# A change to a kernel

A Trainium2 kernel in raw Bass. Each change is traced through the code before it is run; then its result is given, and at the end why.

## The inputs

From the reference program:

~~~python
D_MODEL = 1024
BATCH = 1
SEQ = 512
DEPTH = 2
N_MIXERS = 2
RMS_EPS = 1e-6
NEG_INF = -1e30
A_HEADS = 16
A_KV_HEADS = 4
A_HEAD_DIM = D_MODEL // A_HEADS
A_WINDOW = 128
A_BLOCK = 128
A_IN = (A_HEADS + 2 * A_KV_HEADS) * A_HEAD_DIM
B_HEADS = 8
B_HEAD_DIM = D_MODEL // B_HEADS
B_CONV = 4
B_CHUNK = 64
B_IN = 4 * D_MODEL + 4 * B_HEADS
N_GROUPS = 4
EXPERTS_PER_GROUP = 8
N_EXPERTS = N_GROUPS * EXPERTS_PER_GROUP
TOP_K = 2
D_EXPERT = D_MODEL // 4
kernel_name = "hybrid_swa_gdn_hmoe_encoder"
_drawn_inputs = setup_inputs
def setup_inputs(seed: int = 0) -> dict:
    key = jax.random.key(seed)
    ks = jax.random.split(key, 24)
    n_a = (DEPTH + 1) // 2
    n_b = DEPTH // 2
    f32 = jnp.float32
    def nrm(k, shape, fan_in):
        return jax.random.normal(k, shape, f32) * fan_in ** -0.5
    def gain(k, shape):
        return 1.0 + 0.02 * jax.random.normal(k, shape, f32)
    dt = jnp.exp(jax.random.uniform(ks[12], (n_b, 2, B_HEADS), f32, math.log(1e-3), math.log(1e-1)))
    return {
        "x": jax.random.normal(ks[0], (BATCH, SEQ, D_MODEL), f32),
        "norm_mix": gain(ks[1], (DEPTH, D_MODEL)),
        "norm_ffn": gain(ks[2], (DEPTH, D_MODEL)),
        "attn_w_in": nrm(ks[3], (n_a, D_MODEL, A_IN), D_MODEL),
        "attn_q_gain": gain(ks[4], (n_a, A_HEAD_DIM)),
        "attn_k_gain": gain(ks[5], (n_a, A_HEAD_DIM)),
        "attn_sink": 0.5 * jax.random.normal(ks[6], (n_a, A_HEADS), f32),
        "attn_w_out": nrm(ks[7], (n_a, A_HEADS * A_HEAD_DIM, D_MODEL), A_HEADS * A_HEAD_DIM),
        "gdn_w_in": nrm(ks[8], (n_b, D_MODEL, B_IN), D_MODEL),
        "gdn_conv": nrm(ks[9], (n_b, B_CONV, 3 * D_MODEL), B_CONV),
        "gdn_a_log": jnp.log(jax.random.uniform(ks[10], (n_b, 2, B_HEADS), f32, 1.0, 16.0)),
        "gdn_dt_bias": dt + jnp.log(-jnp.expm1(-dt)),
        "gdn_o_gain": gain(ks[11], (n_b, B_HEAD_DIM)),
        "gdn_w_out": nrm(ks[13], (n_b, D_MODEL, D_MODEL), D_MODEL),
        "moe_w_group": nrm(ks[14], (DEPTH, D_MODEL, N_GROUPS), D_MODEL),
        "moe_b_group": 0.01 * jax.random.normal(ks[15], (DEPTH, N_GROUPS), f32),
        "moe_w_expert": nrm(ks[16], (DEPTH, D_MODEL, N_EXPERTS), D_MODEL),
        "moe_b_expert": 0.01 * jax.random.normal(ks[17], (DEPTH, N_EXPERTS), f32),
        "moe_w_gate": nrm(ks[18], (DEPTH, N_EXPERTS, D_MODEL, D_EXPERT), D_MODEL),
        "moe_w_up": nrm(ks[19], (DEPTH, N_EXPERTS, D_MODEL, D_EXPERT), D_MODEL),
        "moe_w_down": nrm(ks[20], (DEPTH, N_EXPERTS, D_EXPERT, D_MODEL), D_EXPERT),
    }
def setup_inputs(seed=0):
    import zlib
    import numpy as np
    out = dict(_drawn_inputs(seed))
    spreads = {}
    factors = {'attn_k_gain': 2.669, 'gdn_o_gain': 2.962, 'moe_b_group': 2.872, 'attn_sink': 3.303}
    for name, (base, spread) in spreads.items():
        noise = np.random.default_rng([zlib.crc32(name.encode()), seed]).standard_normal(out[name].shape)
        drawn = base * np.exp(spread * noise) if base else spread * noise
        out[name] = __import__('jax').numpy.asarray(drawn.astype(out[name].dtype))
    for name, factor in factors.items():
        out[name] = (out[name] * factor).astype(out[name].dtype)
    return out
~~~

## The kernel

This version passes the check below. Parts that the changes do not touch are left out, as marked.

~~~python
import numpy as np
import concourse.bass as bass
from concourse import mybir
from concourse.alu_op_type import AluOpType as ALU
from contextlib import ExitStack
F32 = mybir.dt.float32
F32R = mybir.dt.float32r
I32 = mybir.dt.int32
ACT = mybir.ActivationFunctionType
AX = mybir.AxisListType.X
P = 128
D = 1024
SEQ = 512
TT = SEQ // P
KC = D // P
EPS = 1e-6
PANEL = 512
# ... lines 18 to 24 left out
GROUPS, PER_GROUP = 4, 8
EXPERTS = GROUPS * PER_GROUP
F = D // 4
FC = F // P
# ... lines 29 to 36 left out
REPEL = -1e30
def build(nc, ap, out):
    ctx = ExitStack()
    with ctx:
        def sb(name, shape, dt=F32):
            return ctx.enter_context(nc.sbuf_tensor(name, shape, dt))
# ... lines 43 to 52 left out
        ht_r, gain_r, ring_r, arena_r = [sb(n + "_r", shape, F32R) for n, shape in SHARED]
        x = sb("x", [P, TT, D])
        hn = sb("hn", [P, TT, D])
        ident = sb("ident", [P, P])
        upper = sb("upper", [P, P])
        ones = sb("ones", [P, P])
        norm_s = sb("norm_s", [P, 3, TT])
# ... lines 60 to 65 stand in the diff
            view = arena[:, at:at + size]
            if len(shape) == 2:
                view = view.rearrange("p (a b) -> p a b", a=shape[0])
            if len(shape) == 3:
                view = view.rearrange("p (a b c) -> p a b c", a=shape[0], b=shape[1])
            return view
# ... lines 72 to 76 left out
            def take(self, *shape):
                view = cut(self.at, *shape)
                self.at += int(np.prod(shape))
                assert self.at <= 18432, self.at
                return view
# ... lines 82 to 124 left out
        def split_low(eng, n, quarters=range(4)):
            for q in quarters:
                eng.wait_ge(panel_high, 4 * PANELS.index(n) + q + 1)
                c = slice(2 * q, 2 * q + 2)
                eng.tensor_tensor(panel(n, False, True)[:, c, :], panel(n)[:, c, :],
                                  panel(n, True, True)[:, c, :].bitcast(F32),
                                  ALU.subtract).then_inc(panel_low[LOW_BY[n]], 1)
# ... lines 132 to 139 left out
        def split_gained_low(dve, n, quarters=range(4)):
            for q in quarters:
                dve.wait_ge(panel_high, 4 * PANELS.index(n) + q + 1)
                for c in (2 * q, 2 * q + 1):
                    last = dve.scalar_tensor_tensor(out=panel(n, False, True)[:, c, :], in0=panel(n)[:, c, :],
                                                    scalar=o_gain[:, c:c + 1],
                                                    in1=panel(n, True, True)[:, c, :].bitcast(F32),
                                                    op0=ALU.mult, op1=ALU.subtract)
                last.then_inc(panel_low[LOW_BY[n]], 1)
        def split_done(pe, n, c):
# ... lines 150 to 156 stand in the diff
                   ht[:, :, :].rearrange("p c n -> p (c n)"), hn[:, :, :].rearrange("p t n -> p (t n)")]
        spare = sb("spare", [P, DN])
        dn_home = [arena[:, ARENA_SLOT + GU:ARENA_SLOT + SLOT], in_ring(2 * PAIR, DN), spare[:, :],
                   arena[:, 2 * D:2 * D + DN], in_ring(GU, DN), in_ring(GU + DN, DN),
# ... lines 161 to 164 left out
        def gate_up(slot):
            return gu_home[slot].rearrange("p (w c m) -> p w c m", w=2, c=KC)
        def down(slot):
            return dn_home[slot].rearrange("p (m n) -> p m n", m=FC)
        def nth_use(of, l, e):
            return l * of.count(of[e]) + of[:e].count(of[e]) + 1
# ... lines 171 to 183 stand in the diff
            def __init__(self, eng, s):
                self.eng, self.s, self.n, self.base = eng, s, 0, 0
            def mark(self, ins):
# ... lines 187 to 191 left out
            def step(self, ins):
                self.wait(self.mark(ins))
        def square_rows(act, t):
            act.activation(hn[:, t, :], x[:, t, :], ACT.Square,
                           accum_out=norm_s[:, 0, t:t + 1]).then_inc(ln["squared"], 1)
        def norm_root(pool, k, t):
            pool.wait_ge(ln["mean"], TT * k + t + 1)
            pool.tensor_tensor(norm_s[:, 2, t:t + 1], norm_s[:, 1, t:t + 1], mhalf[:, 0:1],
                               ALU.pow).then_inc(ln["root"], 1)
        gains = [gain[:, 0, :], gain[:, 1, :], gain2, gain[:, 0, :]]
        def norm_dve(dve, k, t):
            if t == 0:
                dve.wait_ge(gain_in[k % 2], 16 * (1 + k // 2))
            dve.wait_ge(ln["squared"], TT * k + t + 1)
            dve.tensor_scalar(norm_s[:, 1, t:t + 1], norm_s[:, 0, t:t + 1], 1.0 / D, EPS,
                              ALU.mult, ALU.add).then_inc(ln["mean"], 1)
            dve.wait_ge(ln["root"], TT * k + t + 1)
            dve.scalar_tensor_tensor(out=hn[:, t, :], in0=x[:, t, :], scalar=norm_s[:, 2, t:t + 1],
                                     in1=gains[k], op0=ALU.mult, op1=ALU.mult
                                     ).then_inc(ln["rows"], 1)
        def turn_pe(pe, k, t):
            for half in range(2):
# ... lines 214 to 221 stand in the diff
                for half in range(2):
                    act.wait_ge(tp["turned"], 2 * TT * k + 2 * t + 1 + half)
                    last = act.copy(ht_high(k, half)[:, :, t * P:(t + 1) * P],
                                    bank[4 + (2 * t + half) % 4][:, :].rearrange("p (c n) -> p c n", c=4))
                last.then_inc(tp["act"], 1)
                return
            act.wait_ge(tp["turned"], 2 * TT * k + 2 * t + 1)
            act.copy(ht[:, 0:4, t * P:(t + 1) * P],
                     bank[4 + (2 * t) % 4][:, :].rearrange("p (c n) -> p c n", c=4)
                     ).then_inc(tp["act"], 1)
        def turn_dve(dve, k, t):
            if k in SPLIT:
                dve.wait_ge(tp["act"], TT * k + t + 1)
                for half in range(2):
                    last = dve.tensor_tensor(ht_r[:, 4 * half:4 * half + 4, t * P:(t + 1) * P],
                                             bank[4 + (2 * t + half) % 4][:, :].rearrange("p (c n) -> p c n", c=4),
                                             ht_high(k, half)[:, :, t * P:(t + 1) * P].bitcast(F32), ALU.subtract)
                last.then_inc(tp["dve"], 1)
                return
            dve.wait_ge(tp["turned"], 2 * TT * k + 2 * t + 2)
            dve.tensor_copy(ht[:, 4:8, t * P:(t + 1) * P],
                            bank[4 + (2 * t + 1) % 4][:, :].rearrange("p (c n) -> p c n", c=4)
                            ).then_inc(tp["dve"], 1)
        def turned(eng, k, t):
            eng.wait_ge(tp["act"], TT * k + t + 1)
            eng.wait_ge(tp["dve"], TT * k + t + 1)
        back = sem("back_sum")
        def project_back_pe(pe, k, n, tpk):
            for half in range(2):
                for t in range(TT):
                    u = TT * half + t
                    if not half:
                        turned(pe, tpk, t)
                    else:
                        pe.wait_ge(x_half, 2 * TT * k + u - 3)
# ... lines 257 to 278 stand in the diff
        def route_bank(t):
# ... lines 280 to 286 stand in the diff
                                 router[:, l, c, :], start=c == 0, stop=c == KC - 1)
# ... lines 288 to 319 stand in the diff
        k_raw = al.take(TT, A_KV * A_DH)
        k_two = al.take(TT, A_KV, 2 * A_DH)
        square = cut(17408, 2, PANEL)
        al.at = at_raw
# ... lines 324 to 408 left out
        def turn_qk(pe, m):
# ... lines 410 to 414 left out
            for t in range(TT):
                src = k_two[:, t, m, :] if m < 4 else hn[:, t, (m - 4) * P:(m - 3) * P]
                last = pe.transpose(qk_bank(m)[:, t * P:(t + 1) * P], src, ident[:, :])
            last.then_inc(a["qk_turned"], 1)
        def attention_act(act):
            def evacuate(i, t):
# ... lines 421 to 424 left out
                    if u == 4:
                        act.wait_ge(tp["turned"], 2 * TT)
# ... lines 427 to 431 left out
                    else:
                        act.activation(square[:, u % 2, :], b[:, :], ACT.Square).then_inc(a["squares"], 1)
                        act.copy(hn[:, t, j * PANEL:(j + 1) * PANEL], b[:, :]).then_inc(a["proj_free"], 1)
# ... lines 435 to 624 left out
        ml = Layout()
        xg = ml.take(AHEAD // 2, D)
        ml.at = 4 * D
        at_xgt = ml.at
        xgt = ml.take(RING, KC * SLOTS)
        gated = ml.take(F // 2)
        at_hidden = ml.at
        hidden = ml.take(RING, F // 2)
        hidden_t = ml.take(RING, 2 * SLOTS)
        at_y = ml.at
        y_out = ml.take(RING, HALF)
        y_in = [cut(2 * D * t, 2, D) for t in range(TT)]
        ml.at = 2 * D * TT
        logits = ml.take(TT, GROUPS + EXPERTS)
        oh_g = ml.take(TT, GROUPS)
        oh = ml.take(2, TT, EXPERTS)
        stat = ml.take(16, TT)
        g_exp = ml.take(TT, GROUPS)
        revs = ml.take(EXPERTS)
        base = ml.take(EXPERTS)
        payload = ml.take(TT, 2 * 2)
        listed = ml.take(2, 2, TT)
        slot_no = ml.take(P)
        first_of = ml.take(2)
        rank_f = ml.take(2, TT)
# ... lines 650 to 661 stand in the diff
        idx_st = sb("idx_st", [P, 1, 2], I32)
        most_i = sb("most_i", [P, 1], I32)
# ... lines 664 to 671 stand in the diff
        xg_full = [sem(f"xg_full{i}") for i in range(AHEAD)]
        y_stored = [sem(f"y_stored{i}") for i in range(RING)]
        y_back = x_in
        y_sent = x_in + gate_full[0:TT]
# ... lines 676 to 681 left out
        def moe_constants(pool, l, o):
# ... lines 683 to 707 left out
            last.then_inc(s["pool_c"], 1)
# ... lines 709 to 711 left out
        def moe_pool(pool, l, o):
            for t in range(TT):
                norm_root(pool, 2 * l + 1, t)
                pool.wait_ge(ln["rows"], TT * (2 * l + 1) + t + 1)
                pool.dma_start(h_rows[l][t * P:(t + 1) * P, :], hn[:, t, :]).then_inc(s["stored"], 16)
            pool.wait_ge(s["pool_c"], 1 + l * PER["pool_c"])
            pool.wait_ge(s["idx"], 1 + l * PER["idx"])
            pool.wait_ge(s["stored"], 16 * TT * (l + 1))
            def gather(e):
                if e >= AHEAD:
                    pool.wait_ge(s["turned"], e - AHEAD + 1 + l * PER["turned"])
# ... lines 723 to 726 left out
            def scatter(e):
                pool.wait_ge(s["y_copied"], e + 1 + l * PER["y_copied"])
# ... lines 729 to 738 left out
            def ready():
                pool.dma_start(tables[l].rearrange("(p r) w -> p (r w)", p=P), nobody[:, :]
                               ).then_inc(table_in[l], 16)
                pool.wait_ge(s["pos"], 1 + l * PER["pos"])
# ... lines 743 to 773 left out
        def late_passes(eng, l, ready, one_pass):
            eng.wait_ge(s["most"], 1 + l)
            most = eng.value_load(most_i[0:1, 0:1], min_val=0, max_val=SEQ)
            with eng.If(most > SLOTS):
# ... lines 778 to 782 left out
                with eng.Fori(0, EXPERTS) as e:
                    with eng.Fori(1, PASSES) as j:
                        k = e * (PASSES - 1) + j - 1
                        def after(step=None, dma=None, weights=False):
# ... lines 787 to 793 left out
                            eng.wait_ge(s["most"], 1 + l)
                            eng.wait_ge(late_dma[l] if dma else late_step[l], value)
                        one_pass(e, j, after)
# ... lines 797 to 819 stand in the diff
                    last = pe.transpose(bank[0][:, c * SLOTS:(c + 1) * SLOTS],
                                        rows_of(e)[:, c::KC], ident[at, at])
                return last
            def gate_and_up(i, slot):
                w = gate_up(slot)
                for c in range(KC):
# ... lines 826 to 839 left out
            def turn(e):
                pe.wait_ge(xg_full[e % AHEAD], rows_in(l, e))
                if e:
                    pe.wait_ge(s["xgt"], e + l * PER["xgt"])
                turn_rows(e).then_inc(s["turned"], 1)
            def project_down(e):
                slot = DN_OF[e]
                pe.wait_ge(dn_full[slot], 16 * nth_use(DN_OF, l, e))
                pe.wait_ge(s["hid_t"], e + 1 + l * PER["hid_t"])
                if e:
                    pe.wait_ge(s["y_copied"], e + l * PER["y_copied"])
                down_rows(e % RING, slot).then_inc(s["y_sum"], 1)
            def body(e):
# ... lines 853 to 855 left out
                pe.wait_ge(s["xgt"], e + 1 + l * PER["xgt"])
# ... lines 857 to 861 left out
                pe.wait_ge(s["hidden"], e + 1 + l * PER["hidden"])
                if e:
                    pe.wait_ge(s["hid_t"], e + l * PER["hid_t"])
                pe.transpose(bank[2][:, 0:P], hidden[:, e % RING, :], ident[:, :]).then_inc(s["hid_turned"], 1)
            def late(e, j, after):
# ... lines 867 to 870 left out
                gate_and_up(0, GU_LATE).then_inc(late_step[l], 1)
                after("hidden")
                pe.transpose(bank[2][:, 0:P], hidden[:, 0, :], ident[:, :]).then_inc(late_step[l], 1)
# ... lines 874 to 879 stand in the diff
            late_passes(pe, l, None, late)
        def moe_act(act, l):
            act.wait_ge(s["dve"], 1 + l * PER["dve"])
            act.activation(g_exp, g_exp, ACT.Exp).then_inc(s["exp_g"], 1)
            act.wait_ge(s["dve"], 2 + l * PER["dve"])
            act.activation(stat[:, 6, :], stat[:, 5, :], ACT.Exp).then_inc(s["exp_e"], 1)
            act.wait_ge(s["idx"], 1 + l * PER["idx"])
            def take(e):
                act.wait_ge(s["turned"], e + 1 + l * PER["turned"])
                act.copy(xgt[:, e % RING, :], bank[0][:, :]).then_inc(s["xgt"], 1)
            take(0)
            for e in range(EXPERTS):
                act.wait_ge(s["up"], e + 1 + l * PER["up"])
                if e or l:
                    act.wait_ge(s["hidden"], e + l * PER["hidden"])
# ... lines 895 to 897 left out
            def late(e, j, after):
                after("turned")
                act.copy(xgt[:, 0, :], bank[0][:, :]).then_inc(late_step[l], 1)
# ... lines 901 to 955 stand in the diff
            o.step(last)
            o.step(dve.tensor_reduce(pos_f.rearrange("p k t -> p (k t)"), masked.rearrange("p k t e -> p (k t) e"),
                                     AX, ALU.add))
            o.step(dve.tensor_tensor(pos_f, pos_f, rank_f, ALU.add))
            dve.tensor_copy(pos_i[:, :, :], pos_f).then_inc(s["pos"], 1)
            dve.wait_ge(s["exp_g"], 1 + l * PER["exp_g"])
            dve.wait_ge(s["exp_e"], 1 + l * PER["exp_e"])
            o.step(dve.tensor_reduce(stat[:, 7, :], g_exp, AX, ALU.add))
            o.step(dve.tensor_scalar(stat[:, 8, :], stat[:, 6, :], 1.0, None, ALU.add))
# ... lines 965 to 967 left out
            def take_y(e):
                dve.wait_ge(s["y_sum"], e + 1 + l * PER["y_sum"])
# ... lines 970 to 972 left out
            for e in range(EXPERTS):
                dve.wait_ge(s["silu"], e + 1 + l * PER["silu"])
# ... lines 975 to 978 left out
                dve.wait_ge(s["hid_turned"], e + 1 + l * PER["hid_turned"])
# ... lines 980 to 998 left out
        def combine_second(dve, t):
            dve.scalar_tensor_tensor(out=x[:, t, :], in0=y_in[t][:, 1, :],
                                     scalar=stat[:, 11, t:t + 1], in1=x[:, t, :],
                                     op0=ALU.mult, op1=ALU.add).then_inc(s["combined"], 1)
        def finish_dve(dve, o):
            for k in range(2):
                for t in range(TT):
                    dve.wait_ge(y_sent[TT * k + t], Y_SENT[TT * k + t] + 16)
                    for c in (slice(0, D),) if (k, t) != (1, TT - 1) else (slice(0, HALF), slice(HALF, D)):
# ... lines 1008 to 1010 left out
                        if k:
                            last.then_inc(s["combined"], 1)
                        elif t == TT - 1:
                            o.step(last)
        def send_out(sp):
# ... lines 1016 to 1022 left out
            for t in range(TT):
                halves = (slice(0, D),) if t < TT - 1 else (slice(0, HALF), slice(HALF, D))
                for i, c in enumerate(halves):
                    sp.wait_ge(s["combined"], TT + t + 1 + i)
                    sp.dma_start(out[0, t * P:(t + 1) * P, c], x[:, t, c]).then_inc(const_in, 16)
            sp.wait_ge(const_in, GDN_CONSTS_IN + 16 * (TT + 1))
# ... lines 1029 to 1036 left out
        def rows(w):
# ... lines 1038 to 1066 left out
        conv_l.at = at0
# ... lines 1068 to 1074 left out
        gl.at = MASKS_AT + MASKS * P
# ... lines 1076 to 1111 left out
        def col(name, c, hf, d):
# ... lines 1113 to 1121 left out
        def loads_gdn(sp):
            sp.dma_start(ab_w[:, :, :], rows(ap["gdn_w_in"][0])[:, :, 4 * D:]).then_inc(const_in, 16)
# ... lines 1124 to 1238 left out
        def to_channels_pe(pe, unit):
# ... lines 1240 to 1247 left out
            src = k_tok[:, h] if w else q_tok[:, U % 2]
# ... lines 1249 to 1277 left out
        def inverse_pe(pe, p):
            first = p % 2 == 0
# ... lines 1280 to 1446 left out
        def inverse_act(act, p):
            first = p % 2 == 0
# ... lines 1449 to 1467 left out
        def scan_act(act, hf, n):
            if n:
                for d in range(DIRS):
# ... lines 1471 to 1474 left out
                    for h in range(HH):
                        head = hf * HH + h
                        dst = hn[:, c, head * P:(head + 1) * P] if n == 1 else q_part[d][:, h, :]
# ... lines 1478 to 1535 left out
        def inverse_pool(pool, p):
            first = p % 2 == 0
# ... lines 1538 to 1567 left out
        def scan_pool(pool, hf, n):
# ... lines 1569 to 1580 left out
            if n >= 2:
                pool.wait_ge(g["o2"], 8 * hf + 4)
                for d in range(DIRS):
                    dst = hn[:, chunk(n, d), hf * PANEL:(hf + 1) * PANEL]
# ... lines 1585 to 1614 left out
        def gdn_dve(dve, o):
# ... lines 1616 to 1618 left out
            for hf in range(HALVES):
                for unit in UNITS[12 * hf:12 * hf + 12]:
                    U = unit[0]
                    dve.wait_ge(g["u"], U + 1)
                    for k in (1, 0, 3):
                        to, of = (slice(2 - k, SEQ), slice(0, SEQ - 2 + k)) if k < 2 else (slice(0, SEQ - 1), slice(1, SEQ))
# ... lines 1625 to 1660 left out
            for t in range(TT):
                dve.wait_ge(g["zs"], TT + t + 1)
                dve.tensor_tensor(hn[:, t, :], hn[:, t, :], z_gate[:, t, :], ALU.mult).then_inc(g["ready"], 1)
# ... lines 1664 to 1673 left out
        def tokens_dve(dve, o, unit):
            U, hf, w, h, V = unit
            src = bank[4 + U % 2][:, :].rearrange("p (t n) -> p t n", t=TT)
            if V is None:
                dve.wait_ge(g["ta"], U + 1)
                dve.tensor_copy(v_tok2[:, h], src).then_inc(g["tok"], 1)
# ... lines 1680 to 1709 left out
        def inverse_dve(dve, o, p):
            first = p % 2 == 0
# ... lines 1712 to 1773 left out
        def scan_dve(dve, hf, n):
# ... lines 1775 to 1796 left out
            for d in range(DIRS):
                dst = hn[:, chunk(n, d), hf * PANEL:(hf + 1) * PANEL]
                dve.wait_ge(g["av"], 8 * hf + 2 * n + d + 1)
                if n == 0:
                    dve.tensor_copy(dst, bank[4 * d][:, :]).then_inc(g["o2"], 1)
# ... lines 1802 to 1806 left out
                dve.tensor_tensor(dst, dst, bank[4 * d][:, :], ALU.add).then_inc(g["o2"], 1)
        block = ctx.enter_context(nc.Block())
        def load_panel(sp, n, src, freed=None):
            if freed:
                sp.wait_ge(*freed)
            sp.dma_start(panel(n), src).then_inc(panel_full[n % 2], 16)
        def load_gate_up(sp, l, e, freed):
# ... lines 1814 to 1817 left out
            for at, full, name in ((0, gate_full, "moe_w_gate"), (KC * F, up_full, "moe_w_up")):
                src = ap[name][l].rearrange(part, c=KC)[e]
                sp.dma_start(gu_home[slot][:, at:at + KC * F], src).then_inc(full[slot], 16)
        def load_down(sp, l, e, freed):
            slot, before = DN_OF[e], user_before(DN_OF, e)
            for f in (freed if before is None else [(s["y_sum"], before + 1 + l * PER["y_sum"])]):
# ... lines 1824 to 1826 left out
        def moe_first(sp, l):
            freed = [[(a["heads"], A_HEADS)], [(g["o2"], 16)]][l]
            load_gate_up(sp, l, 0, freed)
# ... lines 1830 to 1836 stand in the diff
            dn_freed = [None, ring_end, [(const_in, CONSTS_IN)], [(s["pool_c"], l + 1)], done, done,
                        [(ln["rows"], TT * (2 * l + 2))]]
            load_down(sp, l, 1, dn_freed[1])
            load_down(sp, l, 2, dn_freed[2])
# ... lines 1841 to 1844 left out
            def late(e, j, after):
                after()
                part = "e (p c) f -> e p (c f)"
                for at, name in ((0, "moe_w_gate"), (KC * F, "moe_w_up")):
                    src = ap[name][l].rearrange(part, c=KC)[bass.ds(e, 1)].squeeze(0)
                    sp.dma_start(gu_home[GU_LATE][:, at:at + KC * F], src).then_inc(late_weights[l], 16)
                src = ap["moe_w_down"][l].rearrange("e (p c) n -> e p c n", c=FC)[bass.ds(e, 1)].squeeze(0)
                sp.dma_start(down(DN_LATE), src).then_inc(late_weights[l], 16)
            late_passes(sp, l, None, late)
        def load_constants(sp):
            sp.dma_start(gain[:, 1, :], ap["norm_ffn"][0:1, :].to_broadcast([P, D])).then_inc(gain_in[1], 16)
            sp.dma_start(sink, ap["attn_sink"].to_broadcast([P, A_HEADS])).then_inc(const_in, 16)
            for w, name in enumerate(("attn_q_gain", "attn_k_gain")):
                for two in range(2):
# ... lines 1859 to 1864 stand in the diff
                              ).then_inc(const_in, 16)
                sp.dma_start(router_b[:, l, GROUPS:], ap["moe_b_expert"][l:l + 1, :].to_broadcast([P, EXPERTS])
                              ).then_inc(const_in, 16)
        @block.sync
        def _(sp):
            for t in range(TT):
                sp.dma_start(x[:, t, :], ap["x"][0, t * P:(t + 1) * P, :]).then_inc(x_in[t], 16)
            for i, j in enumerate(IN_ORDER):
                load_panel(sp, i, rows(ap["attn_w_in"][0])[:, :, j * PANEL:(j + 1) * PANEL],
# ... lines 1874 to 1876 left out
            for j in range(2):
                load_panel(sp, 3 + j, rows(ap["attn_w_out"][0])[:, :, j * PANEL:(j + 1) * PANEL],
                           (a["proj"], 4 * j + 8))
                if j == 0:
                    sp.wait_ge(const_in, CONSTS_IN)
                    loads_gdn(sp)
            sp.wait_ge(a["sums"], 12)
            sp.dma_start(gain2, ap["norm_mix"][1:2, :].to_broadcast([P, D])).then_inc(gain_in[0], 16)
# ... lines 1885 to 1900 left out
            sp.dma_start(gain[:, 0, :], ap["norm_ffn"][1:2, :].to_broadcast([P, D])).then_inc(gain_in[1], 16)
# ... lines 1902 to 1904 left out
        def _(pool):
# ... lines 1906 to 1913 left out
            pool.affine_select(out=ident[:, :], in_=ident[:, :], compare_op=ALU.not_equal, fill=1.0, base=0,
                               pattern=[[-1, P]], channel_multiplier=1).then_inc(consts, 1)
            pool.affine_select(out=upper[:, :], in_=upper[:, :], compare_op=ALU.is_gt, fill=0.0, base=0,
                               pattern=[[1, P]], channel_multiplier=-1).then_inc(consts, 1)
            for t in range(TT):
                norm_root(pool, 0, t)
            pool.wait_ge(chain["dve"], 1)
            o.step(pool.affine_select(out=dist, in_=dist, compare_op=ALU.is_ge, fill=FAR, base=0,
# ... lines 1922 to 1927 stand in the diff
            moe_constants(pool, 0, o)
            moe_pool(pool, 0, o)
            for t in range(TT):
# ... lines 1931 to 1935 left out
        def _(act):
            act.dma_start(gain[:, 0, :], ap["norm_mix"][0:1, :].to_broadcast([P, D])).then_inc(gain_in[0], 16)
# ... lines 1938 to 1943 left out
            act.wait_ge(const_in, CONSTS_IN)
# ... lines 1945 to 1951 left out
            act.wait_ge(const_in, GDN_CONSTS_IN)
            act.copy(ab_parts[:, 0, :, :], ab_w[:, :, :]).then_inc(g["split"], 1)
            split_high(act, GB)
            for pair in range(2):
                for t in (2 * pair, 2 * pair + 1):
                    act.wait_ge(s["combined"], t + 1)
# ... lines 1958 to 1964 left out
        def _(pe):
            pe.wait_ge(consts, 2)
            for t in range(TT):
                pe.wait_ge(ln["rows"], t + 1)
# ... lines 1969 to 1975 left out
            for t in range(2):
                pe.wait_ge(ln["rows"], 2 * TT + t + 1)
# ... lines 1978 to 1982 left out
            pe.wait_ge(ln["rows"], 2 * TT + 3)
            turn_pe(pe, 3, 2)
            first_unit_half(pe, 2)
            pe.wait_ge(ln["rows"], 2 * TT + 4)
# ... lines 1987 to 1992 left out
        def _(dve):
            o = Order(dve, chain["dve"])
            dve.wait_ge(chain["pool"], 1)
            for t in range(TT):
                norm_dve(dve, 0, t)
                if t:
                    turn_dve(dve, 0, t - 1)
            turn_dve(dve, 0, TT - 1)
            split_low(dve, 0)
            dve.wait_ge(const_in, CONSTS_IN)
            attention_dve(dve, o)
# ... lines 2004 to 2010 stand in the diff
                              ).then_inc(g["split"], 1)
            split_low(dve, GB)
            for t in range(2):
                combine_best(dve, t, o)
                combine_second(dve, t)
            norm_dve(dve, 2, 0)
            combine_best(dve, 2, o)
            norm_dve(dve, 2, 1)
            turn_dve(dve, 3, 0)
            combine_second(dve, 2)
            turn_dve(dve, 3, 1)
            combine_best(dve, 3, o)
            combine_second(dve, 3)
            norm_dve(dve, 2, 2)
            norm_dve(dve, 2, 3)
# ... lines 2026 to 2032 stand in the diff
def kernel(**inputs):
    import concourse.bacc as bacc
    from concourse.bass_utils import run_bass_kernel_spmd
# ... lines 2036 to 2046 left out
~~~

## The check

Each version is built for the chip and then run in the instruction-level simulator with its race detector on. The run must end, and the outputs must be finite and agree with the reference within bounds. A version can fail by a data race, a semaphore race, a deadlock, NaN or inf, wrong values, a read of memory that it has not written, or a refusal by the build. The simulator fills memory that was never written with NaN and refuses most reads of bytes that still belong to an earlier tile.

## Change 1, to the kernel above

~~~diff
--- before.py
+++ after.py
@@ -60,6 +60,7 @@
         mhalf = sb("mhalf", [P, 32])
         router = sb("router", [P, 2, KC, GROUPS + EXPERTS])
         router_b = sb("router_b", [P, 2, GROUPS + EXPERTS])
+        router_gain = sb("router_gain", [P, 2, KC])
         bank = [ctx.enter_context(nc.psum_tensor(f"bank{i}", [P, PANEL], F32)) for i in range(8)]
         def cut(at, *shape):
             size = int(np.prod(shape))
@@ -150,7 +151,7 @@
             if c % 2 == 0:
                 pe.wait_ge(panel_low[LOW_BY[n]], low_count(n) + c // 2 + 1)
         GU = 2 * KC * F
-        ARENA_SLOT = 8960
+        ARENA_SLOT = 9344
         DN = FC * D
         in_ring = lambda at, size: flat_ring[False][:, at:at + size]
         gu_home = [arena[:, ARENA_SLOT:ARENA_SLOT + GU], in_ring(PAIR, GU), in_ring(PAIR + GU, GU), in_ring(0, GU),
@@ -171,13 +172,13 @@
         def user_before(of, e):
             return max((k for k in range(e) if of[k] == of[e]), default=None)
         const_in = sem("const_in")
-        CONSTS_IN, GDN_CONSTS_IN = 16 * 13, 16 * 25
+        CONSTS_IN, GDN_CONSTS_IN = 16 * 15, 16 * 27
         x_in = [sem(f"rows_in{t}") for t in range(TT)]
         gain_in = [sem("gain_mix_in"), sem("gain_ffn_in")]
         consts = sem("consts")
         ln = {n: sem(f"norm_{n}") for n in ("squared", "mean", "root", "rows")}
         tp = {n: sem(f"turn_{n}") for n in ("turned", "act", "dve")}
-        TPN = [0, 2, 3, 5]
+        RAW = (2, 5)
         chain = {e: sem(f"{e}_chain") for e in ("dve", "act", "pool")}
         table_in = [sem(f"table_in{l}") for l in range(2)]
         class Order:
@@ -214,8 +215,9 @@
                 if t >= 2:
                     pe.wait_ge(tp["dve" if half or k in SPLIT else "act"], TT * k + t - 1)
                 b = bank[4 + (2 * t + half) % 4]
+                rows_of_tile = (x if k in RAW else hn)[:, t, :]
                 for j in range(4):
-                    last = pe.transpose(b[:, j * P:(j + 1) * P], hn[:, t, half * 4 + j::KC], ident[:, :])
+                    last = pe.transpose(b[:, j * P:(j + 1) * P], rows_of_tile[:, half * 4 + j::KC], ident[:, :])
                 last.then_inc(tp["turned"], 1)
         def turn_act(act, k, t):
             if k in SPLIT:
@@ -257,22 +259,26 @@
                     for c in range(KC):
                         if t == 0:
                             split_done(pe, n + half, c)
+                        if half and t and c == 2:
+                            turn_routed(pe, k, tpk + 1, t - 1)
+                        if half and t == TT - 1 and c == 5:
+                            ranks_pe(pe, k, 0)
+                        if half and t and c == 6:
+                            route_pe(pe, k, tpk + 1, t - 1)
                         last = three(pe, bank[u % 4][:, :], ht_parts(tpk, c, slice(t * P, (t + 1) * P)),
                                      panel_parts(n + half, c, slice(0, PANEL)), c == 0, c == KC - 1)
                     last.then_inc(back, 1)
                     if k and u == 0:
                         pe.wait_ge(g["ready"], TT)
                         turn_pe(pe, 4, TT - 1)
-                    if half and t:
-                        pe.wait_ge(ln["rows"], TT * (2 * k + 1) + t)
-                        turn_routed(pe, k, tpk + 1, t - 1)
-                    if half and t >= 2:
-                        route_pe(pe, k, tpk + 1, t - 2)
-            route_pe(pe, k, tpk + 1, TT - 2)
-            pe.wait_ge(ln["rows"], TT * (2 * k + 1) + TT)
+            lists_pe(pe, k, 0)
             turn_routed(pe, k, tpk + 1, TT - 1)
             route_pe(pe, k, tpk + 1, TT - 1)
+            ranks_pe(pe, k, 1)
+            lists_pe(pe, k, 1)
+            totals_pe(pe, k)
         def turn_routed(pe, l, k, t):
+            pe.wait_ge(x_half, 2 * TT * l + TT + t + 1)
             if t >= 2:
                 pe.wait_ge(s["logits"], TT * l + t - 1)
             turn_pe(pe, k, t)
@@ -280,7 +286,7 @@
             return bank[4 + (2 * t) % 4]
         def route_pe(pe, l, k, t):
             if t == 0:
-                pe.wait_ge(const_in, CONSTS_IN)
+                pe.wait_ge(s["gained"], 1)
             turned(pe, k, t)
             for c in range(KC):
                 last = pe.matmul(route_bank(t)[:, 0:GROUPS + EXPERTS], ht[:, c, t * P:(t + 1) * P],
@@ -288,32 +294,29 @@
             last.then_inc(s["routed"], 1)
         def route_dve(dve, l, t):
             dve.wait_ge(s["routed"], TT * l + t + 1)
-            dve.tensor_tensor(logits[:, t, :], route_bank(t)[:, 0:GROUPS + EXPERTS], router_b[:, l, :], ALU.add
-                              ).then_inc(s["logits"], 1)
+            dve.scalar_tensor_tensor(out=logits[:, t, :], in0=route_bank(t)[:, 0:GROUPS + EXPERTS],
+                                     scalar=norm_s[:, 2, t:t + 1], in1=router_b[:, l, :], op0=ALU.mult, op1=ALU.add
+                                     ).then_inc(s["logits"], 1)
         x_half = sem("x_half")
-        def project_back_dve(dve, k, tpk):
-            for half in range(2):
-                for t in range(TT):
-                    u = TT * half + t
-                    dve.wait_ge(back, 2 * TT * k + u + 1)
-                    dst = x[:, t, half * PANEL:(half + 1) * PANEL]
-                    dve.tensor_tensor(dst, dst, bank[u % 4][:, :], ALU.add).then_inc(x_half, 1)
-                    if half:
-                        if t:
-                            turn_dve(dve, tpk + 1, t - 1)
-                        norm_dve(dve, 2 * k + 1, t)
-                        if t >= 2:
-                            route_dve(dve, k, t - 2)
-            route_dve(dve, k, TT - 2)
-            turn_dve(dve, tpk + 1, TT - 1)
-            route_dve(dve, k, TT - 1)
+        def project_back_dve(dve, k, tpk, o):
+            for u in range(2 * TT):
+                half, t = u // TT, u % TT
+                dve.wait_ge(back, 2 * TT * k + u + 1)
+                dst = x[:, t, half * PANEL:(half + 1) * PANEL]
+                dve.tensor_tensor(dst, dst, bank[u % 4][:, :], ALU.add).then_inc(x_half, 1)
+                if half:
+                    if t == 2:
+                        choose_dve(dve, k, 0, o)
+                    turn_dve(dve, tpk + 1, t)
+                    norm_dve(dve, 2 * k + 1, t)
+                    if t == 2:
+                        place_dve(dve, k, 0, o)
+                    route_dve(dve, k, t)
         def project_back_act(act, k, tpk):
             for t in range(TT):
                 act.wait_ge(x_half, 2 * TT * k + TT + t + 1)
                 square_rows(act, t)
-                if t:
-                    turn_act(act, tpk + 1, t - 1)
-            turn_act(act, tpk + 1, TT - 1)
+                turn_act(act, tpk + 1, t)
         al = Layout()
         v_tok = al.take(TT, A_KV * A_DH)
         at_raw = al.at
@@ -650,12 +653,13 @@
         pos_f = ml.take(2, TT)
         most_f = ml.take(1)
         late_f = ml.take(2)
+        oh_sum = ml.take(TT, EXPERTS)
+        masked = ml.take(2, TT, EXPERTS)
         assert ml.at <= ARENA_SLOT and ARENA_SLOT + SLOT <= MASKS_AT
-        at_slot = cut(at_xgt, 2, TT, P)
-        entries = cut(at_y, 2, TT, 2 * EXPERTS)
-        key = cut(at_hidden, TT, EXPERTS)
-        oh_sum = cut(at_hidden + TT * EXPERTS, TT, EXPERTS)
-        masked = cut(at_hidden + 2 * TT * EXPERTS, 2, TT, EXPERTS)
+        at_slot = cut(0, 2, TT, P)
+        entries = cut(1024, 2, TT, 2 * EXPERTS)
+        key = cut(1536, TT, EXPERTS)
+        TURNS = (slice(0, 2), slice(2, 4))
         nobody = sb("nobody", [P, EXPERTS * ROWS * 2 // P])
         pos_i = sb("pos_i", [P, 2, TT], I32)
         idx_i = sb("idx_i", [P, 2, EXPERTS], I32)
@@ -664,8 +668,8 @@
         late_dma = [sem(f"late_dma{l}") for l in range(2)]
         late_weights = [sem(f"late_weights{l}") for l in range(2)]
         late_step = [sem(f"late_step{l}") for l in range(2)]
-        PER = dict(most=1, stored=16 * TT, routed=TT, logits=TT, pool_c=1, dve=2, exp_g=1, exp_e=1, onehots=1,
-                   ranks=1, pos=1, placed=2 * TT, lists=1, idx=1, combined=TT)
+        PER = dict(most=1, stored=16 * TT, routed=TT, logits=TT, pool_c=1, dve=2, exp_g=1, exp_e=1, onehots=2,
+                   ranks=2, totals=1, gained=1, pos=1, placed=2 * TT, lists=1, idx=1, combined=TT)
         PER.update({n: EXPERTS for n in ("st", "turned", "xgt", "up", "silu", "hidden", "hid_turned", "hid_t",
                                          "y_sum", "y_copied")})
         s = {n: sem("moe_" + n) for n in PER}
@@ -797,23 +801,37 @@
                 eng.wait_ge(late_step[l], LATE * LATE_STEPS + 1)
                 eng.wait_ge(late_dma[l], LATE * LATE_DMA)
                 eng.wait_ge(late_weights[l], LATE * LATE_WEIGHTS)
-        def moe_pe(pe, l):
-            pe.wait_ge(s["onehots"], 1 + l * PER["onehots"])
-            pe.matmul(bank[1][:, 0:TT * EXPERTS], upper[:, :], oh_sum.rearrange("p t e -> p (t e)"),
-                      start=True, stop=False)
-            for k in range(TT - 1):
-                pe.matmul(bank[1][:, (k + 1) * EXPERTS:TT * EXPERTS].rearrange("p (t e) -> p t e", e=EXPERTS),
-                          ones[:, :], oh_sum[:, k:k + 1, :].to_broadcast([P, TT - 1 - k, EXPERTS]),
-                          start=False, stop=k == TT - 2)
+        def ranks_pe(pe, l, group):
+            pe.wait_ge(s["onehots"], group + 1 + l * PER["onehots"])
+            first, second = 2 * group, 2 * group + 1
+            def counted(t, to, start):
+                pe.matmul(bank[0][:, to.start * EXPERTS:to.stop * EXPERTS].rearrange("p (t e) -> p t e", e=EXPERTS),
+                          ones[:, :], oh_sum[:, t:t + 1, :].to_broadcast([P, to.stop - to.start, EXPERTS]),
+                          start=start, stop=False)
+            b = rank_bank(group)
+            pe.matmul(b[:, first * EXPERTS:(second + 1) * EXPERTS], upper[:, :],
+                      oh_sum[:, first:second + 1, :].rearrange("p t e -> p (t e)"), start=group == 0, stop=False)
+            pe.matmul(b[:, second * EXPERTS:(second + 1) * EXPERTS], ones[:, :], oh_sum[:, first, :],
+                      start=False, stop=True).then_inc(s["ranks"], 1)
+            if group == 0:
+                for t in range(2):
+                    counted(t, slice(2, 4), t == 0)
+        def rank_bank(group):
+            return bank[(1, 0)[group]]
+        def lists_pe(pe, l, group):
+            for n in range(4 * group, 4 * group + 4):
+                k, t = n // 2 % 2, 2 * group + n % 2
+                pe.wait_ge(s["placed"], n + 1 + l * PER["placed"])
+                last = pe.matmul(bank[2][:, 0:2 * EXPERTS], at_slot[:, k, t, :], entries[:, k, t, :],
+                                 start=n == 0, stop=n == 2 * TT - 1)
+            if group:
+                last.then_inc(s["lists"], 1)
+        def totals_pe(pe, l):
             for k in range(TT):
                 last = pe.matmul(bank[1][:, TT * EXPERTS:(TT + 1) * EXPERTS], ones[:, :], oh_sum[:, k, :],
                                  start=k == 0, stop=k == TT - 1)
-            last.then_inc(s["ranks"], 1)
-            for n in range(2 * TT):
-                pe.wait_ge(s["placed"], n + 1 + l * PER["placed"])
-                last = pe.matmul(bank[2][:, 0:2 * EXPERTS], at_slot[:, n // TT, n % TT, :],
-                                 entries[:, n // TT, n % TT, :], start=n == 0, stop=n == 2 * TT - 1)
-            last.then_inc(s["lists"], 1)
+            last.then_inc(s["totals"], 1)
+        def moe_pe(pe, l):
             def turn_rows(e):
                 at = slice(SLOTS * (e % 2), SLOTS * (e % 2 + 1))
                 for c in range(KC):
@@ -874,6 +892,7 @@
                 after("hid_t")
                 down_rows(0, DN_LATE).then_inc(late_step[l], 1)
             turn(0)
+            pe.wait_ge(s["most"], 1 + l)
             for e in range(EXPERTS):
                 body(e)
             project_down(EXPERTS - 1)
@@ -901,55 +920,66 @@
                 after("gate_up")
                 act.activation(gated, bank[1][:, 0:P], ACT.Silu).then_inc(late_step[l], 1)
             late_passes(act, l, None, late)
-        def moe_dve(dve, l, o):
-            lg = logits[:, :, 0:GROUPS]
+        def choose_dve(dve, l, group, o):
+            ts = TURNS[group]
+            lg = logits[:, ts, 0:GROUPS]
             def bc(v, n):
-                return v.unsqueeze(2).to_broadcast([P, TT, n])
-            def first_max(src, n, col, dst):
-                o.step(dve.tensor_reduce(stat[:, col, :], src, AX, ALU.max))
-                kk = key[:, :, 0:n]
-                o.step(dve.tensor_tensor(kk, src, bc(stat[:, col, :], n), ALU.is_equal))
-                o.step(dve.tensor_tensor(kk, kk, revs[:, 0:n].unsqueeze(1).to_broadcast([P, TT, n]), ALU.mult))
-                o.step(dve.tensor_reduce(stat[:, 15, :], kk, AX, ALU.max))
-                o.step(dve.tensor_tensor(dst, kk, bc(stat[:, 15, :], n), ALU.is_equal))
-            dve.wait_ge(s["pool_c"], 1 + l * PER["pool_c"])
-            dve.wait_ge(s["logits"], TT * (l + 1))
-            first_max(lg, GROUPS, 0, oh_g)
-            dve.tensor_tensor(g_exp, lg, bc(stat[:, 0, :], GROUPS), ALU.subtract).then_inc(s["dve"], 1)
-            o.step(dve.tensor_scalar(oh_g, oh_g, -1.0, -REPEL, ALU.add, ALU.mult))
+                return v.unsqueeze(2).to_broadcast([P, 2, n])
+            def first_max(src, n, at, dst):
+                o.step(dve.tensor_reduce(stat[:, at, ts], src, AX, ALU.max))
+                kk = key[:, ts, 0:n]
+                o.step(dve.tensor_tensor(kk, src, bc(stat[:, at, ts], n), ALU.is_equal))
+                o.step(dve.tensor_tensor(kk, kk, revs[:, 0:n].unsqueeze(1).to_broadcast([P, 2, n]), ALU.mult))
+                o.step(dve.tensor_reduce(stat[:, 15, ts], kk, AX, ALU.max))
+                o.step(dve.tensor_tensor(dst, kk, bc(stat[:, 15, ts], n), ALU.is_equal))
+            if group == 0:
+                dve.wait_ge(s["pool_c"], 1 + l * PER["pool_c"])
+            dve.wait_ge(s["logits"], TT * l + ts.stop)
+            first_max(lg, GROUPS, 0, oh_g[:, ts])
+            last = dve.tensor_tensor(g_exp[:, ts], lg, bc(stat[:, 0, ts], GROUPS), ALU.subtract)
+            if group:
+                last.then_inc(s["dve"], 1)
+            o.step(dve.tensor_scalar(oh_g[:, ts], oh_g[:, ts], -1.0, -REPEL, ALU.add, ALU.mult))
             e4 = "p t (g e) -> p t g e"
-            o.step(dve.tensor_tensor(masked[:, 0].rearrange(e4, g=GROUPS),
-                                     logits[:, :, GROUPS:].rearrange(e4, g=GROUPS),
-                                     oh_g.unsqueeze(3).to_broadcast([P, TT, GROUPS, PER_GROUP]), ALU.add))
-            first_max(masked[:, 0], EXPERTS, 1, oh[:, 0])
-            o.step(dve.scalar_tensor_tensor(out=masked[:, 1], in0=oh[:, 0], scalar=2 * REPEL, in1=masked[:, 0],
-                                            op0=ALU.mult, op1=ALU.add))
-            first_max(masked[:, 1], EXPERTS, 2, oh[:, 1])
-            dve.tensor_tensor(oh_sum, oh[:, 0], oh[:, 1], ALU.add).then_inc(s["onehots"], 1)
-            dve.tensor_tensor(stat[:, 5, :], stat[:, 2, :], stat[:, 1, :], ALU.subtract).then_inc(s["dve"], 1)
+            o.step(dve.tensor_tensor(masked[:, 0, ts].rearrange(e4, g=GROUPS),
+                                     logits[:, ts, GROUPS:].rearrange(e4, g=GROUPS),
+                                     oh_g[:, ts].unsqueeze(3).to_broadcast([P, 2, GROUPS, PER_GROUP]), ALU.add))
+            first_max(masked[:, 0, ts], EXPERTS, 1, oh[:, 0, ts])
+            o.step(dve.scalar_tensor_tensor(out=masked[:, 1, ts], in0=oh[:, 0, ts], scalar=2 * REPEL,
+                                            in1=masked[:, 0, ts], op0=ALU.mult, op1=ALU.add))
+            first_max(masked[:, 1, ts], EXPERTS, 2, oh[:, 1, ts])
+            dve.tensor_tensor(oh_sum[:, ts], oh[:, 0, ts], oh[:, 1, ts], ALU.add).then_inc(s["onehots"], 1)
+            last = dve.tensor_tensor(stat[:, 5, ts], stat[:, 2, ts], stat[:, 1, ts], ALU.subtract)
+            if group:
+                last.then_inc(s["dve"], 1)
             for k in range(2):
-                dve.tensor_tensor(entries[:, k].rearrange("p t (w e) -> p t w e", w=2),
-                                  oh[:, k].unsqueeze(2).to_broadcast([P, TT, 2, EXPERTS]),
-                                  listed[:, k].rearrange("p w t -> p t w").unsqueeze(3).to_broadcast(
-                                      [P, TT, 2, EXPERTS]), ALU.mult)
-            dve.wait_ge(s["ranks"], 1 + l * PER["ranks"])
-            found = bank[1][:, 0:TT * EXPERTS].rearrange("p (t n) -> p t n", t=TT)
+                dve.tensor_tensor(entries[:, k, ts].rearrange("p t (w e) -> p t w e", w=2),
+                                  oh[:, k, ts].unsqueeze(2).to_broadcast([P, 2, 2, EXPERTS]),
+                                  listed[:, k, :, ts].rearrange("p w t -> p t w").unsqueeze(3).to_broadcast(
+                                      [P, 2, 2, EXPERTS]), ALU.mult)
+        def place_dve(dve, l, group, o):
+            ts = TURNS[group]
+            dve.wait_ge(s["ranks"], group + 1 + l * PER["ranks"])
+            found = rank_bank(group)[:, ts.start * EXPERTS:ts.stop * EXPERTS].rearrange("p (t n) -> p t n", t=2)
             for k in range(2):
-                last = dve.tensor_tensor(masked[:, k], found, oh[:, k], ALU.mult)
+                last = dve.tensor_tensor(masked[:, k, ts], found, oh[:, k, ts], ALU.mult)
             o.step(last)
-            o.step(dve.tensor_reduce(rank_f.rearrange("p k t -> p (k t)"), masked.rearrange("p k t e -> p (k t) e"),
-                                     AX, ALU.add))
+            o.step(dve.tensor_reduce(rank_f[:, :, ts], masked[:, :, ts], AX, ALU.add))
             for k in range(2):
-                for t in range(TT):
+                for t in range(ts.start, ts.stop):
                     dve.tensor_scalar(at_slot[:, k, t, :], slot_no, rank_f[:, k, t:t + 1], None, ALU.is_equal
                                       ).then_inc(s["placed"], 1)
-            o.step(dve.tensor_reduce(most_f, bank[1][:, TT * EXPERTS:(TT + 1) * EXPERTS], AX, ALU.max))
-            dve.tensor_copy(most_i[:, :], most_f).then_inc(s["most"], 1)
+        def moe_dve(dve, l, o):
+            choose_dve(dve, l, 1, o)
+            place_dve(dve, l, 1, o)
             dve.wait_ge(s["lists"], 1 + l * PER["lists"])
             for w in range(2):
                 last = dve.tensor_scalar(idx_i[:, w, :], bank[2][:, w * EXPERTS:(w + 1) * EXPERTS],
                                          first_of[:, w:w + 1], None, ALU.add)
             last.then_inc(s["idx"], 1)
+            dve.wait_ge(s["totals"], 1 + l * PER["totals"])
+            o.step(dve.tensor_reduce(most_f, bank[1][:, TT * EXPERTS:(TT + 1) * EXPERTS], AX, ALU.max))
+            dve.tensor_copy(most_i[:, :], most_f).then_inc(s["most"], 1)
             for k in range(2):
                 last = dve.tensor_tensor(masked[:, k], oh[:, k], base.unsqueeze(1).to_broadcast([P, TT, EXPERTS]),
                                          ALU.mult)
@@ -1830,7 +1860,7 @@
             load_down(sp, l, 0, freed)
         def moe_sync(sp, l):
             b = 2 * TT * l
-            kept_rows = [(s["stored"], 16 * TT * (l + 1)), (tp["turned"], 2 * TT * (TPN[2 * l + 1] + 1))]
+            kept_rows = [(s["stored"], 16 * TT * (l + 1))]
             half_way, done = [(back, b + TT)], [(back, b + 2 * TT)]
             gu_freed = [None, half_way, half_way, done, [(s["routed"], TT * (l + 1))], kept_rows]
             ring_end = [[(a["heads"], A_HEADS)], [(g["zp"], 8)]][l]
@@ -1859,6 +1889,8 @@
                     sp.dma_start(qk_gain[two * A_DH:(two + 1) * A_DH, w:w + 1],
                                   ap[name].rearrange("a d -> d a")).then_inc(const_in, 16)
             for l in range(2):
+                sp.dma_start(router_gain[:, l, :], ap["norm_ffn"][l].rearrange("(p c) -> p c", c=KC)
+                             ).then_inc(const_in, 16)
                 sp.dma_start(router[:, l, :, 0:GROUPS], rows(ap["moe_w_group"][l])).then_inc(const_in, 16)
                 sp.dma_start(router[:, l, :, GROUPS:], rows(ap["moe_w_expert"][l])).then_inc(const_in, 16)
                 sp.dma_start(router_b[:, l, 0:GROUPS], ap["moe_b_group"][l:l + 1, :].to_broadcast([P, GROUPS])
@@ -1922,6 +1954,12 @@
                                       pattern=[[1, BAND]], channel_multiplier=-1))
             o.step(pool.affine_select(out=dist, in_=dist, compare_op=ALU.is_ge, fill=FAR, base=2 * P,
                                       pattern=[[-1, BAND]], channel_multiplier=1))
+            pool.wait_ge(const_in, CONSTS_IN)
+            for l in range(2):
+                last = pool.tensor_tensor(router[:, l], router[:, l],
+                                          router_gain[:, l, :].unsqueeze(2).to_broadcast([P, KC, GROUPS + EXPERTS]),
+                                          ALU.mult)
+            last.then_inc(s["gained"], 1)
             attention_pool(pool)
             pool.wait_ge(a["heads"], A_HEADS)
             masks_pool(pool, o)
@@ -2004,7 +2042,7 @@
             for t in range(TT):
                 turn_dve(dve, 1, t)
             masks_dve(dve, o)
-            project_back_dve(dve, 0, 1)
+            project_back_dve(dve, 0, 1, o)
             moe_dve(dve, 0, o)
             dve.wait_ge(g["split"], 1)
             dve.tensor_tensor(ab_parts[:, 1, :, :], ab_w[:, :, :], ab_parts[:, 0, :, :].bitcast(F32), ALU.subtract
@@ -2026,7 +2064,7 @@
             turn_dve(dve, 3, 2)
             turn_dve(dve, 3, 3)
             gdn_dve(dve, o)
-            project_back_dve(dve, 1, 4)
+            project_back_dve(dve, 1, 4, o)
             moe_dve(dve, 1, o)
             finish_dve(dve, o)
 _OUT = ((1, SEQ, D), "float32")
~~~

### Trace

1. Hunks in order.
- `router_gain` [P,2,8] is added.
- `ARENA_SLOT` goes 8960→9344.
- The constants counts become 16*15 and 16*27. `TPN` is dropped and `RAW=(2,5)` added.
- `turn_pe` reads x for those k.
- `project_back_pe` puts turn, rank and route work inside the c loop. `turn_routed` waits `x_half`, and `route_pe` waits `gained`.
- `route_dve` scales by `norm_s[:,2,t]`. The DVE and ACT loops turn tile t in the same trip.
- `oh_sum` and `masked` get their own arena space. `at_slot`, `entries` and `key` move to 0..1664.
- PER changes for `onehots`, `ranks`, `totals` and `gained`.
- The rank and list matmuls are split into two groups over banks 0, 1 and 2. PE waits `most`.
- `moe_dve` is split into choose and place.
- `kept_rows` loses its `turned` wait.
- Two DMAs and one Pool multiply loop are added.

2. Counts. The old constants are sink 1, `qk_gain` 2*2=4, and 4 per layer: 8. The sum is 13. One more DMA per layer gives 15, and the later total moves 25→27. `send_out` counts from the name `GDN_CONSTS_IN`, so it follows.

3. Gain algebra. Does `router_gain` use the channel order of `router`? The transposes take `half * 4 + j::KC`, so chunk c on partition p is channel 8p+c. The gain is `"(p c) -> p c"`, the same order. x·(gain·W)·root + bias equals the old logits up to rounding. The Pool multiply waits `const_in` at 240. `gained` rides on its second instruction, and each Pool core takes instructions in order, so it covers layer 0 too. PE waits `gained` at 1. Both operands are SBUF fp32, legal for Pool.

4. Arena bytes. From 8192: logits 144→8336, oh_g→8352, oh→8608, stat→8672, g_exp→8688, revs→8720, base→8752, payload→8768, listed→8784, slot_no→8912, first_of→8914, rank_f→8922, pos_f→8930, most_f→8931, late_f→8933, oh_sum→9061, masked→9317. That is at most 9344. The slot ends at 9344+6144=15488. `MASKS_AT` is left out, so this side of the assert is not visible. The new tensor costs 64 bytes.

5. PE and DVE trips in the second half, layer 0.
- u=4: PE fills bank 0. DVE adds (`x_half`=5) and then waits `turned` for tile 0.
- u=5: at c=2 PE waits `x_half`≥5, transposes tile 0 into banks 4 and 5; at c=6 `route_pe(0)` runs in bank 4. DVE finishes turn, norm and route 0, then adds u=5.
- u=6: at c=2 the wait is 6, which is met; route 1 goes to bank 6.
- u=7: at c=2 the wait is 7, DVE's add for u=6. The wait `logits`≥1 frees bank 4, and `tp` act/dve≥TT*k+1 frees banks 4 and 5. At c=5 `ranks_pe(0)` waits `onehots`≥1. DVE runs `choose_dve(0)` straight after the u=6 add, needing `logits`≥2, already its own. At c=6 `route_pe(2)` needs DVE's turn 2, which follows choose. DVE's `place_dve(0)` needs `ranks`≥1, issued at c=5.

No cycle appears here.

6. After the loop. `lists_pe(0)` needs `placed`≥4, from place(0). `turn_routed(3)` needs `x_half`≥8, the u=7 add, which DVE reaches after `route_dve(2)`. `route_pe(3)` needs turn 3. `ranks_pe(1)` needs `onehots`≥2 from `choose_dve(1)` in `moe_dve`. Then place(1) gives `placed` 8, then lists and totals. Pool roots come from `moe_pool` after `moe_constants`, which DVE already depended on. ACT does square t and then turn t, and square needs only `x_half`. The chain runs to its end. At layer 1 `2*TT*l+TT+t+1` starts at 13, and `x_half` stands at 12 plus the u=4 add.

7. Can rank matmuls hit undrained project banks? `ranks_pe(0)` writes banks 1 and 0 while bank 3 accumulates. Banks 0, 1 and 2 (u=4, 5, 6) were read by DVE before choose(0) incremented `onehots`. The interleaved accumulation into bank 3 is in another bank, so its bits survive.

8. The accumulate bits. Bank 1: upper over columns 0:64 with start, then ones into 32:64 without. Bank 0: `counted(0)` starts on 64:128, `counted(1)` adds, and in group 1 upper is issued with `start=group == 0`, false, then ones·tile 2 into 96:128. Nothing else writes bank 0 between; turn and route use banks 4 to 7. The PSUM page's rule, that one start clears the whole bank per quadrant, therefore does no harm. Tile 3 gets totals 0+1+2 and its own prefix, as before. Bank 2: start only at n=0, and n=4..7 add. Visits n→(k,t) are 0:(0,0), 1:(0,1), 2:(1,0), 3:(1,1), 4:(0,2), the order in which `place_dve` increments `placed`.

9. Bank collisions. `totals_pe` restarts bank 1 after `placed`≥8, so DVE's read of bank 1 in place(0) is over. DVE reads the totals after `s["totals"]`. Expert gate and up matmuls reuse bank 1, and the new `pe.wait_ge(s["most"], 1 + l)` precedes them. `turn(0)` reuses bank 0 after `xg_full`, which follows `idx`, after place(1). Bank 2 is likewise past the `idx` reads.

10. Low arena addresses. at_slot 0..1024, entries 1024..1536 and key 1536..1664 lie under `xg`. `gather` waits `idx`, which DVE increments after `lists`, so PE has read them. `dn_home[3]` covers 2048..4096, disjoint. The remaining question is whether the PE's split `ht_high` operands, still read at u=7 when choose(0) writes, sit below 1664. Its definition is left out. `v_tok` at the start of the attention layout is dead by then, since `back` follows attention on PE.

11. x and hn. PE transposes x[:,t] after both adds. The next writer of x is DVE's combine, after its own `turned` wait. hn is now written by ACT's square and DVE's norm with no PE reader, so `kept_rows` needs only the stores. ht of tile t-1 is overwritten after the transposes issued behind u=4+t-1's last reader; matmuls complete in program order. ht is reloaded after `routed`.

12. DVE details. `norm_s[:,2,t]` is waited through `root` in `norm_dve(t)`, just before `route_dve(t)`. One PSUM input only there. `router_b` was covered by DVE's CONSTS_IN wait. `choose_dve(0)` waits `pool_c` for `revs` and `listed`. Group 0 gives no `dve` increment; group 1's two increments match PER 2 and cover the earlier in-order writes. `pos_f`'s later use of `masked` follows stepped reads.

13. Weighing. No printed line gives a race, cycle or wrong index. The riskiest access is the rank work in banks 0 and 1 inside u=7's accumulation, closed by `pe.wait_ge(s["onehots"], group + 1 + ...)` behind the u=6 add. What remains uncertain is `MASKS_AT`, `ht_high` and any unseen use of `TPN`. The forecast is that the version passes.

Verdict before the run: it passes the check (chance of passing: 82 in 100).

### Result

The version passed the check. It also gave the right result on a Trainium2 chip.

## Why change 1 passed

A near version failed with a data race:

~~~text
PsumBankConflict: PSUM bank conflict (core 0): DVE READ(bank1) and the earlier PE WRITE(bank1) both use PSUM bank 1, partitions 0-31, and nothing orders them: the earlier instruction is PE instruction #1011 and engine DVE is only synchronized with PE instructions through #1009.
Prior Instruction I-4945 :  PE Matmult out=[dt.float32@bank1_set+64:[[512, 128], [1, 64]]] in=[dt.float32@arena_set+1696:[[18432, 128], [0, 2], [1, 32]], dt.float32@ones_set:[[128, 128], [1, 128]]] start_tensor_calc=False stop_tensor_calc=False tile_size=(128, 128) tile_position=(0, 0) 
[cut]
~~~

From that version to this one (the hunks that bear on the fault; 2 others are left out):

~~~diff
--- before.py
+++ after.py
@@ -805,16 +805,18 @@
             pe.wait_ge(s["onehots"], group + 1 + l * PER["onehots"])
             first, second = 2 * group, 2 * group + 1
-            def counted(t, to):
-                return bank[1][:, to.start * EXPERTS:to.stop * EXPERTS].rearrange("p (t e) -> p t e", e=EXPERTS), \
-                    oh_sum[:, t:t + 1, :].to_broadcast([P, to.stop - to.start, EXPERTS])
-            pe.matmul(bank[1][:, first * EXPERTS:(second + 1) * EXPERTS], upper[:, :],
+            def counted(t, to, start):
+                pe.matmul(bank[0][:, to.start * EXPERTS:to.stop * EXPERTS].rearrange("p (t e) -> p t e", e=EXPERTS),
+                          ones[:, :], oh_sum[:, t:t + 1, :].to_broadcast([P, to.stop - to.start, EXPERTS]),
+                          start=start, stop=False)
+            b = rank_bank(group)
+            pe.matmul(b[:, first * EXPERTS:(second + 1) * EXPERTS], upper[:, :],
                       oh_sum[:, first:second + 1, :].rearrange("p t e -> p (t e)"), start=group == 0, stop=False)
-            dst, src = counted(first, slice(second, second + 1))
-            last = pe.matmul(dst, ones[:, :], src, start=False, stop=True)
-            last.then_inc(s["ranks"], 1)
+            pe.matmul(b[:, second * EXPERTS:(second + 1) * EXPERTS], ones[:, :], oh_sum[:, first, :],
+                      start=False, stop=True).then_inc(s["ranks"], 1)
             if group == 0:
                 for t in range(2):
-                    dst, src = counted(t, slice(2, 4))
-                    pe.matmul(dst, ones[:, :], src, start=t == 0, stop=False)
+                    counted(t, slice(2, 4), t == 0)
+        def rank_bank(group):
+            return bank[(1, 0)[group]]
         def lists_pe(pe, l, group):
             for n in range(4 * group, 4 * group + 4):
@@ -891,4 +893,5 @@
                 down_rows(0, DN_LATE).then_inc(late_step[l], 1)
             turn(0)
+            pe.wait_ge(s["most"], 1 + l)
             for e in range(EXPERTS):
                 body(e)
@@ -958,5 +961,5 @@
             ts = TURNS[group]
             dve.wait_ge(s["ranks"], group + 1 + l * PER["ranks"])
-            found = bank[1][:, ts.start * EXPERTS:ts.stop * EXPERTS].rearrange("p (t n) -> p t n", t=2)
+            found = rank_bank(group)[:, ts.start * EXPERTS:ts.stop * EXPERTS].rearrange("p (t n) -> p t n", t=2)
             for k in range(2):
                 last = dve.tensor_tensor(masked[:, k, ts], found, oh[:, k, ts], ALU.mult)
~~~

The change keeps PE issuing after it has released DVE. In `ranks_pe(pe, l, 0)` the ones matmul carries `.then_inc(s["ranks"], 1)`, and two `counted` matmuls follow it. `place_dve(dve, l, 0, o)` may start as soon as `ranks` arrives, and nothing orders it against those two.

They are harmless because `counted` writes `bank[0]` while group 0 is read through `return bank[(1, 0)[group]]`, that is bank 1. Group 1 reads bank 0 only after its own `ranks` increment. That sits on a later matmul, and the Trainium skill's PSUM page says matmuls complete in program order.

In the near version, `counted` and `found` both used `bank[1]`. The message names a PE write at `bank1_set+64`, 64 columns wide, from `arena_set+1696`. Its source repeats 32 columns twice, as `counted` does, and it has `start_tensor_calc=False` where the code has `start=t == 0`, so it is t = 1: the second `counted` matmul. DVE was ordered only through #1009, and the write was #1011. The columns were disjoint from group 0's 0 to 63, but the message objects to the shared bank, and the PSUM page gives the same bank-by-quadrant rule. The later `pe.wait_ge(s["most"], 1 + l)` similarly keeps expert matmuls off bank 1 until the totals are read; its absence failing is not run.

The trace in hindsight. The forecast was right. Step 8 came nearest: it places group 0's ranks in bank 1 and both `counted` matmuls in bank 0, but only checks the accumulate bits. No step asks what PE still writes after the `ranks` increment, which is the hazard the near version hit. Step 9 checks bank 1 only against `totals_pe` and the expert matmuls, and step 13 names the `onehots` wait, which guards earlier reads, not this one. One label is wrong: step 4 calls its figures arena bytes, but 8192 to 9344 count fp32 elements per partition; the sums and the comparison with `ARENA_SLOT` still hold. Steps 4, 10 and 13 leave `MASKS_AT`, `ht_high` and `TPN` open because their lines are left out; the pass shows that the assert held and no stale name broke the build, and the detector reported nothing on the low arena addresses.

To carry over. When matmuls are split into groups and a semaphore increment sits before the group's last matmul, list every PE write after that increment and check that it stays off the PSUM bank the released engine reads, even where the columns are disjoint, or that PE first waits until that read is over.
